# A change to a kernel

A Trainium2 kernel in raw Bass. Each change is traced through the code before it is run; then its result is given, and at the end why.

## The inputs

From the reference program:

~~~python
D_MODEL = 2048
BATCH = 1
SEQ = 256
DEPTH = 1
CHUNK = 64
D_MIX = D_MODEL
D_A = D_MIX // 2
D_B = D_MIX - D_A
GROUP_DIM = 64
N_GROUPS_A = D_A // GROUP_DIM
N_GROUPS_B = D_B // GROUP_DIM
CONV_A_WIDTH = 3
CONV_B_WIDTH = 31
D_IN = 3 * D_A + 2 * D_B
D_FF = 4 * D_MODEL
EPS = 1e-6
DEPTH_2 = 2
N_A_LAYERS = DEPTH_2 // 2
N_B_LAYERS = DEPTH_2 - N_A_LAYERS
RMS_EPS = 1e-6
E_A = D_MODEL
POOL_WINDOWS = (2, 4, 8, 16)
N_POOL_GROUPS = len(POOL_WINDOWS)
POOL_GROUP_DIM = E_A // N_POOL_GROUPS
HEAD_DIM = 128
HEADS_PER_GROUP = D_MODEL // HEAD_DIM
DILATED_PAIRS = ((128, 1), (512, 4), (2048, 16))
N_DIL_GROUPS = len(DILATED_PAIRS)
E_B = HEADS_PER_GROUP * HEAD_DIM
ROPE_THETA = 10000.0
NEG_INF = -1e30
_drawn_inputs = setup_inputs
def setup_inputs(seed=0):
    out = dict(first_inputs(seed))
    for name, value in second_inputs(seed + 1).items():
        if name != "x":
            out[name + "_2"] = value
    return out
def setup_inputs(seed=0):
    import zlib
    import numpy as np
    out = dict(_drawn_inputs(seed))
    spreads = {}
    factors = {'conv_b_bias': 2.733,
     'ln_b_gain': 5.51,
     'ln_b_bias': 6.906,
     'mix_post_gain': 3.548,
     'mlp_pre_gain': 4.074,
     'mlp_post_gain': 4.588,
     'norm_kv_2': 4.753,
     'norm_b_2': 4.571}
    for name, (base, spread) in spreads.items():
        noise = np.random.default_rng([zlib.crc32(name.encode()), seed]).standard_normal(out[name].shape)
        drawn = base * np.exp(spread * noise) if base else spread * noise
        out[name] = __import__('jax').numpy.asarray(drawn.astype(out[name].dtype))
    for name, factor in factors.items():
        out[name] = (out[name] * factor).astype(out[name].dtype)
    return out
~~~

## The kernel

This version passes the check below. Parts that the changes do not touch are left out, as marked.

~~~python
from contextlib import ExitStack
import numpy as np
import concourse.bass as bass
from concourse import mybir
from concourse.alu_op_type import AluOpType as ALU
F32 = mybir.dt.float32
F32R = mybir.dt.float32r
ACT = mybir.ActivationFunctionType
AX_X = mybir.AxisListType.X
P = 128
TOKENS = 256
HALVES = TOKENS // P
D = 2048
KT = D // P
# ... lines 15 to 20 left out
HEADS = D // P
GROUPS = 3
# ... lines 23 to 30 left out
RAW_SLOTS = 4
SPLIT_SLOTS = 8
NARROW = 256
WIDE = 512
SUPER = 1024
SUPERS = D_FF // SUPER
Z_TILES = SUPER // P
PIECES = [slice(c, c + WIDE) for c in range(0, D, WIDE)]
EARLY = 3
LATE = 1
# ... lines 41 to 52 left out
class Signal:
    def __init__(self, sem):
        self.sem = sem
        self.count = 0
        self.values = {}
        self.counted = False
    def inc(self, *events, by=1):
        self.count += by
        for event in events:
            self.values[event] = self.count
        return self.sem, by
    def at(self, event):
        return self.sem, self.values[event] if self.counted else 1
# ... lines 66 to 70 left out
class Aside:
# ... lines 72 to 75 left out
    def begin(self, steps):
        next(steps)
        self.left.append(steps)
    def step(self):
        while self.left:
            try:
                next(self.left[0])
                return
            except StopIteration:
                self.left.pop(0)
    def finish(self):
        while self.left:
            self.step()
def run_all(steps):
    for _ in steps:
        pass
class Job:
    def __init__(self, weight, first_tile, tiles, c0, wide):
# ... lines 94 to 102 left out
        self.count = len(self.units)
        self.direct = False
        self.id = self.at = self.last = self.pair = self.bank = self.before = self.freed = None
def build(nc, t, out):
    ctx = ExitStack()
    with ctx:
# ... lines 109 to 114 left out
        raw = sb("raw_weights", [P, RAW_SLOTS, UNIT])
        high = sb("weights_high", [P, SPLIT_SLOTS, UNIT], F32R)
        low = sb("weights_low", [P, SPLIT_SLOTS, UNIT], F32R)
# ... lines 118 to 139 left out
        raw_ready = [signal(f"raw_ready{i}") for i in range(RAW_SLOTS)]
# ... lines 141 to 155 left out
        high_done = signal("high_done")
# ... lines 157 to 171 left out
        low_done = signal("low_done")
# ... lines 173 to 200 left out
        mix_b = [j for i in range(pairs) for j in (parts_in[4][i], parts_in[3][i])]
# ... lines 202 to 205 left out
        up = [narrow_jobs(w_up, KT, s * SUPER, SUPER) for s in range(SUPERS)]
        down = [wide_jobs(w_down, s * Z_TILES, Z_TILES) for s in range(SUPERS)]
# ... lines 208 to 224 left out
        gates = narrow_jobs(w_in_b, KT, GROUPS * D, D)
        proj_b = wide_jobs(w_out_b)
        order = mix_b + mix_a + begun + ended + proj + up[0]
        for s in range(1, SUPERS):
            order += up[s] + down[s - 1]
        order += down[-1] + pool_u + [j for _, _, j in gates_and_groups] + proj_a
        order += vals + keys + [j for b in queries for j in b] + gates + proj_b
        for job in mix_b[2:] + mix_a + group_jobs:
# ... lines 233 to 236 left out
        for n, job in enumerate(order):
# ... lines 238 to 242 left out
            elif job is begun[2] or job in group_jobs:
# ... lines 244 to 251 left out
            job.before = [in_bank[bank] for bank in banks_of] if job not in ended else [None, None]
            for part, bank in enumerate(banks_of):
                in_bank[bank] = (job, part)
            job.freed = [(taken if job.wide else gathered, (job.id, part)) for part in (0, 1)]
        for job in ended + proj:
            job.freed = [(squared, (job.id, half)) for half in (0, 1)]
        for job in down[0] + vals:
            job.freed = [(kept, (job.id, half)) for half in (0, 1)]
        for i in range(pairs):
            if i > 0:
                mix_b[2 * i].freed = [(squashed, ("gate_b", i))]
                mix_b[2 * i + 1].freed = [(g_made, i)]
            mix_a[3 * i].freed = [(kept, ("c", i))]
            mix_a[3 * i + 1].freed = [(product, ("cv", i))]
            mix_a[3 * i + 2].freed = [(product, ("y_a", i))]
        for i, job in enumerate(group_jobs):
            job.freed = [(product, ("grp", i))]
# ... lines 269 to 316 left out
        def parts_of_x(buf, kts, halves):
            toks = slice(halves[0] * P, (halves[-1] + 1) * P)
            return bufs[buf][:, kts, 0, toks], bufs[buf][:, kts, 1, toks]
        BOTH = (0, 1)
# ... lines 321 to 335 left out
        def sync(e):
            issued = 0
            def loads(upto):
                nonlocal issued
                while issued <= min(upto, total - 1):
                    n, slot = issued, issued % RAW_SLOTS
                    src, k = units[n]
                    dst = raw[:, slot, :].rearrange("p (k n) -> p k n", k=k)
                    if n >= RAW_SLOTS:
                        e.wait_ge(*low_done.at(n - RAW_SLOTS))
                    e.dma_start(dst, src).then_inc(*raw_ready[slot].inc(n, by=16))
                    issued += 1
            def through(job):
                loads(job.last + SPLIT_SLOTS + RAW_SLOTS - 1)
# ... lines 350 to 354 left out
            loads(RAW_SLOTS - 1)
            e.dma_start(resid[:, 1, :], x_in[:, 1, :]).then_inc(*x_ready[1].inc("x", by=16))
            loads(SPLIT_SLOTS - 1)
# ... lines 358 to 365 left out
            loads(SPLIT_SLOTS + RAW_SLOTS - 2)
# ... lines 367 to 370 left out
            load_row(1, "mlp_pre", t["mlp_pre_gain"][0])
# ... lines 372 to 375 left out
            through(up[0][1])
            e.wait_ge(*taken.at((proj[-1].id, 1)))
            load_row(0, "mlp_post", t["mlp_post_gain"][0])
            e.wait_ge(*row_scaled.at(("up", 1, 3)))
            load_row(1, "norm_a", t["norm_a_2"][0])
# ... lines 381 to 388 left out
            through(gates[-2])
            e.wait_ge(*scored.at((HEADS - 1, 1)))
# ... lines 391 to 401 left out
        def tensor(e):
            aside = Aside()
            seen = set()
            def x_there(event):
                if event is not None and event not in seen:
                    seen.add(event)
                    e.wait_ge(*x_low.at(event))
            def bank_free(job, part):
                if job.before[part] is not None:
                    before, its = job.before[part]
                    freed, event = before.freed[its]
                    e.wait_ge(*freed.at(event))
            def direct_unit(job, buf, first, u, comes):
                n = job.at + u
                s = n % SPLIT_SLOTS
                wh = high[:, s, :].rearrange("p (k n) -> p k n", n=NARROW)
                wl = low[:, s, :].rearrange("p (k n) -> p k n", n=NARROW)
                o, x = of_job(job), bufs[buf]
                e.wait_ge(*low_done.at(n))
                if u == 0:
                    bank_free(job, 0)
                for k in range(job.per_unit):
                    kt = u * job.per_unit + k
                    for h in BOTH:
                        x_there(comes(first + kt, h))
# ... lines 427 to 432 left out
                                        stop=kt == job.tiles - 1 and f == 1)
                made.then_inc(*unit_used.inc(n))
            def narrow_unit(job, buf, first, u, halves, low_halves, comes):
                n = job.at + u
                s = n % SPLIT_SLOTS
                wh = high[:, s, :].rearrange("p (k n) -> p k n", n=NARROW)
                wl = low[:, s, :].rearrange("p (k n) -> p k n", n=NARROW)
# ... lines 440 to 446 stand in the diff
                        x_there(comes(first + kt, h))
                    opens = kt == 0 and halves[0] == 0
                    for f in range(2):
                        bank = 2 * job.pair + f
                        if opens:
                            bank_free(job, f)
                        o = banks[:, bank, :].rearrange("p (a n) -> p a n", a=2)
                        if len(halves) == 2:
                            o_both, rhs = banks[:, bank, :], x[:, first + kt, :, :].rearrange("p a n -> p (a n)")
                        else:
                            o_both, rhs = o[:, :, toks], x[:, first + kt, :, toks]
                        made = e.matmul(o_both, wh[:, k, f * P:(f + 1) * P], rhs, start=opens, stop=False)
                    for f in range(2 if low_halves else 0):
                        o = banks[:, 2 * job.pair + f, :].rearrange("p (a n) -> p a n", a=2)
                        made = e.matmul(o[:, 0, low_toks], wl[:, k, f * P:(f + 1) * P], x[:, first + kt, 0, low_toks],
                                        start=False, stop=kt == job.tiles - 1)
                if halves[-1] == 1:
                    made.then_inc(*unit_used.inc(n))
            def narrow(job, buf, comes, first=0):
                for u in range(job.count):
                    if job.direct:
                        direct_unit(job, buf, first, u, comes)
                    else:
# ... lines 470 to 482 stand in the diff
            def wide_unit(job, buf, first, u, half, opens, closes, comes):
                n = job.at + u
                s = n % SPLIT_SLOTS
                wh = high[:, s, :].rearrange("p (k n) -> p k n", n=WIDE)
                wl = low[:, s, :].rearrange("p (k n) -> p k n", n=WIDE)
                o, x = bank_at(2 * job.pair + half), bufs[buf]
                toks = slice(half * P, (half + 1) * P)
                if opens and u == 0:
                    bank_free(job, half)
                if half == 0:
                    e.wait_ge(*low_done.at(n))
                for k in range(job.per_unit):
                    kt = u * job.per_unit + k
                    x_there(comes(first + kt, half))
# ... lines 497 to 501 left out
            def wide(job, buf, comes, first=0, opens=True, closes=True):
                for u in range(job.count):
                    made = wide_unit(job, buf, first, u, 0, opens, closes, comes)
                    if u == job.count - 1:
                        made.then_inc(*unit_used.inc(("half", job.id)))
                    made = wide_unit(job, buf, first, u, 1, opens, closes, comes)
                    made.then_inc(*unit_used.inc(job.at + u))
                    aside.step()
            def wide_by_half(jobs, buf, comes, first, after_first):
                for half in range(HALVES):
                    for job in jobs:
                        for u in range(job.count):
                            made = wide_unit(job, buf, first, u, half, True, True, comes)
                            if half == 1:
                                made.then_inc(*unit_used.inc(job.at + u))
                                aside.step()
                            elif u == job.count - 1:
                                made.then_inc(*unit_used.inc(("half", job.id)))
                    if half == 0:
                        aside.begin(after_first())
            def turned(name, half, pause, each=1, before=None):
                for _ in range(pause):
                    yield
                n = wide_rows[:, half, :]
                for c in range(len(PIECES)):
                    e.wait_ge(*row_scaled.at((name, half, c)))
                    if before is not None:
                        x_there((*before, c))
                    for i in range(WIDE // P):
                        k = c * (WIDE // P) + i
                        made = e.transpose(aux[:, c, i * P:(i + 1) * P], n[:, k * P:(k + 1) * P], ident[:, :])
                    made.then_inc(*rows_turned.inc((name, half, c)))
                    if pause and (c + 1) % each == 0:
                        yield
            def by_four(name):
# ... lines 537 to 544 stand in the diff
                for j in range(TILES_A):
                    made = e.transpose(aux[:, 3, j * ROWS:(j + 1) * ROWS], staging[:, j * P:(j + 1) * P],
                                       ident[0:ROWS, 0:ROWS])
                made.then_inc(*features_turned.inc("features"))
            def mean_of(name, src, bank):
                for j in range(TILES_A):
                    made = e.matmul(aux[:, bank, 0:TOKENS], mean_ones[:, :], src[:, j, :],
                                    start=j == 0, stop=j == TILES_A - 1)
                made.then_inc(*averaged.inc(name))
            def layer_norm():
                for _ in range(3):
# ... lines 556 to 559 left out
                yield
                yield
                yield
                yield
                e.wait_ge(*centred_squared.at("all"))
                mean_of("square", squares, 1)
                yield
# ... lines 567 to 573 stand in the diff
                narrow(mix_b[2 * i + 1], "a", by_four("mix"))
                aside.add(convolve_pauses())
            aside.add(layer_norm())
            for job in mix_a:
                narrow(job, "a", by_four("mix"))
            def mixed_comes(k, h):
                return ("y_a", k // 2) if k < TILES_A else ("y_b", (k - TILES_A) // 2)
            for job in begun:
                if job.pair == 2:
                    x_there(("mix", 1, 2))
                    e.wait_ge(*features_made.at("features"))
                wide(job, "b", mixed_comes, 0, True, False)
            aside.finish()
            for job in ended:
                wide(job, "b", mixed_comes, TILES_A, False, True)
            def add_normed(name, half, pause):
                yield from turned(name, half, pause, 2)
            def first_rows():
# ... lines 592 to 594 left out
                yield from turned("up", 0, 7, 2)
            wide_by_half(proj, "b", mixed_comes, 0, first_rows)
            aside.finish()
            narrow_by_half(up[0][0:2], "a", by_four("up"), lambda: run_all(turned("up", 1, 0, before=("up", 0))))
            for job in up[0][2:]:
                narrow(job, "a", by_four("up"))
            def z_comes(s):
                return lambda k, h: ("z", s, (k % Z_TILES) // 2)
            for s in range(1, SUPERS):
                for job in up[s]:
                    narrow(job, "a", by_four("up"))
                for job in down[s - 1]:
                    wide(job, "b", z_comes(s - 1), ((s - 1) % 2) * Z_TILES)
            s, first = SUPERS - 1, ((SUPERS - 1) % 2) * Z_TILES
            for job in down[s][:-2]:
                wide(job, "b", z_comes(s), first)
            wide_by_half(down[s][-2:], "b", z_comes(s), first, lambda: turned("pool", 0, 7, 2, ("up", 1)))
            aside.finish()
            narrow_by_half(pool_u[0:2], "a", by_four("pool"),
                           lambda: run_all(turned("pool", 1, 0, before=("pool", 0))))
            for job in pool_u[2:]:
                narrow(job, "a", by_four("pool"))
            for kind, i, job in gates_and_groups:
                if kind == "gate":
                    narrow(job, "a", by_four("pool"))
# ... lines 620 to 625 left out
            wide_by_half(proj_a[-1:], "b", gated_comes, 0, lambda: turned("keys", 0, 3, 1, ("pool", 1)))
            aside.finish()
            def second_keys():
                run_all(turned("keys", 1, 0, before=("keys", 0)))
                yield
            wide_by_half(vals[0:1], "a", by_four("keys"), 0, second_keys)
            aside.finish()
            aside.begin(turned("queries", 0, 3, 2, ("keys", 1)))
            aside.begin(turned("queries", 1, 1, 2, ("queries", 0)))
            for job in vals[1:]:
                wide(job, "a", by_four("keys"))
            for job in keys:
                narrow(job, "a", by_four("keys"))
            heads_done = 0
            def attend(head):
# ... lines 641 to 647 stand in the diff
                        e.wait_ge(*rotated.at(("query", b, GROUPS - 1)))
                        if head == 0:
                            e.wait_ge(*rotated.at(("key", len(keys) - 1)))
                            x_there(("queries", 1, 3))
                        else:
                            x_there(("head", head - 1))
                            e.wait_ge(*softened.at(("masked", head - 1, 1)))
# ... lines 655 to 659 left out
                for _ in range(3):
# ... lines 661 to 667 left out
                for _ in range(1 if head < HEADS - 4 else 2):
# ... lines 669 to 680 left out
            for b in range(batches):
                for g, job in enumerate(queries[b]):
                    narrow(job, "b", by_four("queries"))
                    if g == 0 and b >= 2:
                        while heads_done < 2 * (b - 1):
                            aside.step()
                aside.add(attend(2 * b))
                aside.add(attend(2 * b + 1))
            for i, job in enumerate(gates):
                narrow(job, "b", by_four("queries"))
                while heads_done < 2 * (i + 1):
                    aside.step()
                if i == len(gates) - 2:
                    aside.finish()
# ... lines 695 to 701 left out
        def scalar(e):
# ... lines 703 to 705 left out
            def highs(upto):
                nonlocal highs_made
                while highs_made <= min(upto, total - 1):
                    n, r, s = highs_made, highs_made % RAW_SLOTS, highs_made % SPLIT_SLOTS
                    e.wait_ge(*raw_ready[r].at(n))
                    if n >= SPLIT_SLOTS:
                        e.wait_ge(*unit_used.at(n - SPLIT_SLOTS))
# ... lines 713 to 722 stand in the diff
                    s, event = part_free[pair]
                    e.wait_ge(*s.at(event))
            def part(job):
                e.wait_ge(*unit_used.at(job.last))
                part_there(job.pair)
                e.activation(part_of(job), pair_of(job)[:, :, TOKENS:2 * TOKENS], ACT.Copy).then_inc(
                    *part_copied.inc(job.id))
                part_free[job.pair] = (gathered, (job.id, 0))
            def squares_of(event, half, c, src, junk):
                e.activation(junk, src, ACT.Square, accum_out=sumsq[:, half, c:c + 1]).then_inc(*squared.inc(*event))
            def split(event, buf, kts, halves, src, scale=1.0):
                e.activation(parts_of_x(buf, kts, halves)[0], src, ACT.Copy, scale=scale).then_inc(*x_high.inc(event))
            def turned(name, half, buf, pause, each=1, free=None):
                for _ in range(pause):
                    yield
                for c in range(len(PIECES)):
                    e.wait_ge(*rows_turned.at((name, half, c)))
                    if free is not None and c == 0:
                        e.wait_ge(*unit_used.at(free))
                    split((name, half, c), buf, four(c), (half,), aux[:, c, :].rearrange("p (k n) -> p k n", n=P))
                    if pause and (c + 1) % each == 0:
                        yield
            e.dma_start(ident[:, :], t["c_ident"]).then_inc(*ident_ready.inc("ident", by=16))
            e.wait_ge(*consts_made.at("ones"))
            e.activation(rstd[:, 0:1], mean_ones[:, 0:1], ACT.Tanh).then_inc(*squashed.inc("table"))
            def squares_of_x(half):
                e.wait_ge(*x_ready[half].at("x"))
# ... lines 750 to 760 stand in the diff
            def layer_norm():
                for _ in range(3):
                    yield
                yield
                e.wait_ge(*layer_normed.at(("centred", 1)))
                e.activation(squares, conv, ACT.Square).then_inc(*centred_squared.inc("all"))
                yield
# ... lines 768 to 773 left out
                for i in range(pairs):
                    two = slice(2 * i, 2 * i + 2)
# ... lines 776 to 780 left out
                    e.activation(squares[:, two, :], conv[:, two, :], ACT.Tanh, scale=0.5).then_inc(
                        *squashed.inc(("y_b", i)))
                    e.wait_ge(*product.at(("y_b", i)))
                    split(("y_b", i), "b", slice(TILES_A + 2 * i, TILES_A + 2 * i + 2), BOTH, squares[:, two, :], 0.5)
                    yield
            def convolve(i):
                tiles = (2 * i, 2 * i + 1)
                e.wait_ge(*g_made.at(i))
                if i == 0:
                    e.wait_ge(*features_made.at("features"))
# ... lines 791 to 808 left out
            for i in range(pairs):
                gate, val = mix_b[2 * i:2 * i + 2]
# ... lines 811 to 824 left out
            for i in range(pairs):
# ... lines 826 to 832 left out
                for n in range(b_job.at, b_job.last + 1):
                    freed(n)
# ... lines 835 to 840 left out
                split(("y_a", i), "b", slice(2 * i, 2 * i + 2), BOTH, conv3)
            for job in begun:
                units_of(job)
            aside.finish()
# ... lines 845 to 858 left out
            after = proj[0].at + SPLIT_SLOTS
            take_normed(3, proj[0], 0)
            highs(after)
            sums_of_squares("up", 0)
            highs(after + 2)
            run_all(turned("up", 0, "a", 0, 1, mix_a[-1].last))
            highs(after + 5)
            take_normed(3, proj[0], 1)
            highs(after + 6)
            sums_of_squares("up", 1)
            highs(after + 7)
            run_all(turned("up", 1, "a", 0))
            def take_up(s, c, free):
                job, k = up[s][c], (s % 2) * Z_TILES + 2 * c
# ... lines 873 to 876 left out
                split(("z", s, c), "b", slice(k, k + 2), BOTH, value_of(job))
            def take_down(s, c, half):
                job, dst = down[s][c], wide_rows[:, half, PIECES[c]]
# ... lines 880 to 882 left out
                if s == SUPERS - 1:
                    e.wait_ge(*taken.at((job.id, half)))
                    part_there(half)
                    squares_of([("down", half, c)], half, c, dst, partial[:, half, :])
                    part_free[half] = (squared, ("down", half, c))
            for c in range(len(up[0])):
                units_of(up[0][c])
                take_up(0, c, proj[-1].last)
            for s in range(1, SUPERS):
                for c, job in enumerate(up[s]):
                    units_of(job)
                    take_up(s, c, down[s - 2][-1].last if s > 1 else proj[-1].last)
                for c, job in enumerate(down[s - 1]):
# ... lines 896 to 899 left out
            for c in range(2):
                units_of(down[s][c])
                take_down(s, c, 0)
                take_down(s, c, 1)
            after = down[s][2].at + SPLIT_SLOTS
            take_down(s, 2, 0)
            take_down(s, 3, 0)
            highs(after)
            sums_of_squares("pool", 0)
            highs(after + 2)
            run_all(turned("pool", 0, "a", 0, 1, up[s][-1].last))
            highs(after + 5)
            take_down(s, 2, 1)
            take_down(s, 3, 1)
            highs(after + 6)
            sums_of_squares("pool", 1)
            highs(after + 7)
            run_all(turned("pool", 1, "a", 0))
            for i, job in enumerate(pool_u):
# ... lines 919 to 926 left out
                if j == jobs_g - 1:
                    e.wait_ge(*pooled.at(("early", g)))
                    if g == 0:
                        e.wait_ge(*unit_used.at(down[-1][-1].last))
                    other = sum_a if (POOL_WINDOWS[g].bit_length() - 1) % 2 == 0 else sum_b
                    split(("pooled", g), "b", slice(g * tiles_g, (g + 1) * tiles_g), BOTH, other[:, :, POOL_PAD:])
            for kind, i, job in gates_and_groups:
                units_of(job)
                if kind == "group":
                    if i % jobs_g == jobs_g - 1:
                        g = i // jobs_g
                        e.wait_ge(*product.at(("grp", i)))
                        split(("grp", g), "b", slice(g * tiles_g, (g + 1) * tiles_g), BOTH,
# ... lines 940 to 961 left out
            aside.begin(turned("keys", 0, "a", 2, 1, pool_gate[-1].last))
            units_of(proj_a[-1])
            take_added("x_a", 3, 1)
            aside.finish()
            run_all(turned("keys", 1, "a", 0))
# ... lines 967 to 975 left out
            for half in range(HALVES):
                aside.begin(turned("queries", half, "b", 1 if half else 3, 2, proj_a[-1].last))
            for n in range(vals[1].at, vals[1].last + 1):
                freed(n)
                if n == vals[1].at + 5:
                    aside.finish()
                    keep_vals(0)
            keep_vals(1)
            for c in range(2, len(vals)):
                units_of(vals[c])
                keep_vals(c)
            for i in range(len(keys)):
                units_of(keys[i])
                part(keys[i])
                part_free[keys[i].pair] = (rotated, ("key", i))
# ... lines 991 to 997 stand in the diff
                    e.wait_ge(*softened.at(("negated", head, half)))
                    e.activation(e_buf[:, own, :], e_buf[:, own, :], ACT.Exp, bias=st[:, 1:2],
                                 accum_out=st[:, 2:3]).then_inc(*exped.inc((head, half)))
                for half, own in enumerate(blocks_of):
                    st, w = soft[:, half, :], e3[:, own, 0, :]
                    e.wait_ge(*softened.at(("summed", head, half)))
                    e.activation(w, w, ACT.Copy, scale=st[:, 3:4]).then_inc(*weighed.inc((head, half)))
                for _ in range(3):
# ... lines 1006 to 1012 left out
                for _ in range(1 if head < HEADS - 4 else 2):
# ... lines 1014 to 1017 left out
                split(("head", head), "a", slice(head, head + 1), BOTH, aux[:, 0:1, 0:TOKENS])
                yield
                heads_done += 1
            for b in range(batches):
                for g, job in enumerate(queries[b]):
                    units_of(job)
                    if g == 0 and b >= 2:
                        while heads_done < 2 * (b - 1):
                            aside.step()
                    part(job)
                    part_free[job.pair] = (rotated, ("query", b, g))
# ... lines 1029 to 1038 stand in the diff
                split(("gate", i), "a", slice(2 * i, 2 * i + 2), BOTH, value_of(job), 0.5)
                part_free[job.pair] = (product, ("gate", i))
                if i == len(gates) - 2:
                    aside.finish()
            def final_norm(half):
                e.wait_ge(*rstd_made.at(("final", half)))
                for c in range(2):
# ... lines 1046 to 1058 left out
        def vector(e):
            aside = Aside()
            value_free = [None, None]
            lows_made = 0
            def lows(upto):
                nonlocal lows_made
                while lows_made <= min(upto, total - 1):
                    n, r, s = lows_made, lows_made % RAW_SLOTS, lows_made % SPLIT_SLOTS
                    e.wait_ge(*high_done.at(n))
                    e.tensor_tensor(low[:, s, :], raw[:, r, :], high[:, s, :].bitcast(F32),
# ... lines 1069 to 1078 stand in the diff
                if value_free[job.pair] is not None:
                    s, event = value_free[job.pair]
                    e.wait_ge(*s.at(event))
                e.tensor_tensor(value_of(job), pair_of(job)[:, :, 0:TOKENS], part_of(job), ALU.add).then_inc(
                    *gathered.inc((job.id, 0), (job.id, 1)))
            def split(event, buf, kts, halves, src, scale=1.0):
                hi, lo = parts_of_x(buf, kts, halves)
                e.wait_ge(*x_high.at(event))
# ... lines 1087 to 1106 left out
            def turned(name, half, buf, pause, each=1):
                for _ in range(pause):
                    yield
                for c in range(len(PIECES)):
                    split((name, half, c), buf, four(c), (half,), aux[:, c, :].rearrange("p (k n) -> p k n", n=P))
                    if pause and (c + 1) % each == 0:
                        yield
            e.memset(eps[:, :], EPS).then_inc(*consts_made.inc("eps"))
            e.memset(mean_ones[:, :], 1.0 / D_A).then_inc(*consts_made.inc("ones"))
            e.wait_ge(*squashed.at("table"))
            mean_squares("mix", 0, ("mix", 0, 3))
            scale_rows("mix", 0, 0, "mix_pre")
# ... lines 1119 to 1129 stand in the diff
                for k in range(1, TAPS_OUT + 1):
                    for f in range(2):
                        j = 2 * i + f
                        if pauses_before(k, f):
                            yield
                        if k == 1:
                            e.wait_ge(*conv_begun.at(j))
# ... lines 1137 to 1144 left out
                    e.tensor_tensor(conv[:, two, :], conv[:, two, :], products_of(k), ALU.add).then_inc(
                        *conv_b_done.inc(("sum", i, k)))
                yield
            def layer_norm():
                for _ in range(3):
# ... lines 1150 to 1164 left out
                for i in range(pairs):
                    two = slice(2 * i, 2 * i + 2)
                    e.tensor_tensor(conv[:, two, :], conv[:, two, :], inv_twice, ALU.mult).then_inc(
                        *layer_normed.inc(("scaled", i)))
                    e.wait_ge(*squashed.at(("y_b", i)))
                    e.scalar_tensor_tensor(squares[:, two, :], squares[:, two, :], 1.0, conv[:, two, :],
                                           ALU.add, ALU.mult).then_inc(*product.inc(("y_b", i)))
                    e.wait_ge(*product.at(("y_b", i)))
                    split(("y_b", i), "b", slice(TILES_A + 2 * i, TILES_A + 2 * i + 2), BOTH, squares[:, two, :], 0.5)
                    yield
            for i in range(pairs):
                gate, val = mix_b[2 * i:2 * i + 2]
                units_of(gate)
                if i == 0:
                    e.wait_ge(*features_turned.at("features"))
                    f = aux[:, 3, 0:TILES_A * ROWS].rearrange("p (a b) -> p a b", a=TILES_A)
                    for lo, hi, scale in ((ROW_CONV_B, ROW_CONV_A, 0.5), (ROW_CONV_A, ROW_SCALE, 1.0),
                                          (ROW_SCALE, ROWS, 0.5)):
                        e.tensor_scalar(feature[:, :, lo:hi], f[:, :, lo:hi], scale, None, ALU.mult).then_inc(
                            *features_made.inc("features"))
                    e.wait_ge(*row_scaled.at(("mix", 1, 3)))
# ... lines 1186 to 1201 left out
            for i in range(pairs):
# ... lines 1203 to 1224 left out
                split(("y_a", i), "b", slice(2 * i, 2 * i + 2), BOTH, conv3)
            for job in begun:
                units_of(job)
            aside.finish()
# ... lines 1229 to 1239 left out
            def add_normed(name, half, gain, summed, meanwhile):
                n, h = wide_rows[:, half, :], resid[:, half, :]
                mean_squares((name, "post"), half, summed)
                lows(meanwhile[0])
                e.wait_ge(*rstd_made.at(((name, "post"), half)))
                for c, cols in enumerate(PIECES):
                    e.scalar_tensor_tensor(h[:, cols], n[:, cols], rstd[:, half:half + 1], h[:, cols],
                                           ALU.mult, ALU.add).then_inc(*residual_added.inc((name, half, c)))
                lows(meanwhile[1])
                mean_squares(name, half, (name, half, 3))
                lows(meanwhile[2])
                scale_rows(name, half, 1, gain)
            def first_rows_split(name, after):
                for c, n in enumerate((after + 2, after + 2, after + 3, after + 3)):
                    split((name, 0, c), "a", four(c), (0,), aux[:, c, :].rearrange("p (k n) -> p k n", n=P))
                    lows(n)
            after = proj[0].at + SPLIT_SLOTS
            take_normed(3, proj[0], 0)
# ... lines 1258 to 1264 stand in the diff
                gather(job)
                v = value_of(job)
                e.wait_ge(*gathered.at((job.id, 0)))
                e.scalar_tensor_tensor(v, v, 0.0, v, ALU.max, ALU.mult).then_inc(*product.inc(("z", s, c)))
                e.wait_ge(*product.at(("z", s, c)))
                split(("z", s, c), "b", slice(k, k + 2), BOTH, v)
                value_free[job.pair] = (x_low, ("z", s, c))
            def add_down(s, c, half):
                job, dst = down[s][c], wide_rows[:, half, PIECES[c]]
                if s > 0:
                    e.wait_ge(*unit_used.at(("half", job.id) if half == 0 else job.last))
                    before = down[s - 1][c]
                    freed, event = before.freed[half]
                    e.wait_ge(*freed.at(event))
                    e.tensor_tensor(dst, dst, banks[:, 2 * job.pair + half, :], ALU.add).then_inc(
                        *taken.inc((job.id, half)))
            def take_down(s, c, half, added=False):
# ... lines 1282 to 1284 left out
                if s == SUPERS - 1:
                    e.wait_ge(*squared.at(("down", half, c)))
                    e.wait_ge(*row_ready[0].at("mlp_post"))
                    e.tensor_tensor(dst, dst, rows[0][:, PIECES[c]], ALU.mult).then_inc(
                        *product.inc(("down", half, c)))
            for c in range(len(up[0])):
                units_of(up[0][c])
                take_up(0, c)
            for s in range(1, SUPERS):
                for c, job in enumerate(up[s]):
                    units_of(job)
                    take_up(s, c)
                for c, job in enumerate(down[s - 1]):
# ... lines 1298 to 1301 left out
            for c in range(2):
                units_of(down[s][c])
                take_down(s, c, 0)
                take_down(s, c, 1)
            after = down[s][2].at + SPLIT_SLOTS
            take_down(s, 2, 0)
            take_down(s, 3, 0)
            e.wait_ge(*product.at(("down", 0, 3)))
            add_normed("pool", 0, "norm_a", ("down", 0, 3), (after - 1, after, after + 1))
            add_down(s, 2, 1)
            first_rows_split("pool", after)
# ... lines 1313 to 1319 stand in the diff
                e.wait_ge(*kept.at(("u", (g + 1) * jobs_g - 1)))
                if g:
                    e.wait_ge(*x_low.at(("pooled", g - 1)))
                while shift < window:
                    dst = spare[0]
                    e.tensor_tensor(dst[:, :, POOL_PAD:], src[:, :, POOL_PAD:],
                                    src[:, :, POOL_PAD - shift:POOL_PAD - shift + TOKENS], ALU.add).then_inc(
# ... lines 1327 to 1342 left out
                split(("pooled", g), "b", slice(g * tiles_g, (g + 1) * tiles_g), BOTH, other[:, :, POOL_PAD:])
# ... lines 1344 to 1355 left out
            for kind, i, job in gates_and_groups:
                units_of(job)
                if kind == "group":
# ... lines 1359 to 1363 left out
                    if i % jobs_g == jobs_g - 1:
                        g = i // jobs_g
                        split(("grp", g), "b", slice(g * tiles_g, (g + 1) * tiles_g), BOTH,
# ... lines 1367 to 1378 left out
            def norm_keys(half, pause):
# ... lines 1380 to 1383 left out
                yield from turned("keys", half, "a", pause)
# ... lines 1385 to 1389 left out
            aside.begin(norm_keys(0, 2))
            units_of(proj_a[-1])
            take_added(proj_a[-1], 3, 1)
            aside.finish()
# ... lines 1394 to 1402 left out
            def norm_queries(half, pause):
# ... lines 1404 to 1409 left out
                yield from turned("queries", half, "b", pause, 2)
            e.wait_ge(*const_ready.at("consts"))
            run_all(norm_keys(1, 0))
            units_of(vals[0])
            for half in range(HALVES):
                aside.begin(norm_queries(half, 1 if half else 3))
            for job in vals[1:]:
                units_of(job)
            e.wait_ge(*spilled[0].at("x"))
            e.wait_ge(*spilled[1].at("x"))
            e.wait_ge(*row_scaled.at(("queries", 1, 3)))
            for i in range(len(keys)):
                units_of(keys[i])
                gather(keys[i])
                rotate(("key", i), keys[i], key_t[:, 2 * i:2 * i + 2, :])
# ... lines 1425 to 1431 stand in the diff
                    e.wait_ge(*scored.at((head, half)))
                    if head:
                        e.wait_ge(*weights_turned.at(head - 1))
                    e.scalar_tensor_tensor(e_buf[:, own, :], ps, SCORE_SCALE, mask, ALU.mult, ALU.add).then_inc(
                        *softened.inc(("masked", head, half)))
                    e.wait_ge(*softened.at(("masked", head, half)))
                    e.tensor_reduce(st[:, 0:1], e_buf[:, own, :], mybir.AxisListType.XY, ALU.max).then_inc(
# ... lines 1439 to 1451 left out
                for _ in range(3):
                    yield
                for _ in range(1 if head < HEADS - 4 else 2):
                    yield
                split(("head", head), "a", slice(head, head + 1), BOTH, aux[:, 0:1, 0:TOKENS])
                yield
                heads_done += 1
            for b in range(batches):
                for g, job in enumerate(queries[b]):
                    units_of(job)
                    if g == 0 and b >= 2:
                        while heads_done < 2 * (b - 1):
                            aside.step()
                    gather(job)
                    if b >= 2:
                        e.wait_ge(*scored.at((2 * (b - 2) + 1, 1)))
                    rotate(("query", b, g), job, query_t[:, b % 2, g, :, :])
# ... lines 1469 to 1478 stand in the diff
                e.wait_ge(*product.at(("silu", i)))
                e.wait_ge(*x_low.at(("head", 2 * i + 1)))
                e.tensor_tensor(part, act_a[:, k, 0, :].bitcast(F32), act_a[:, k, 1, :].bitcast(F32),
                                ALU.add).then_inc(*product.inc(("whole", i)))
                e.wait_ge(*product.at(("whole", i)))
                e.tensor_tensor(v, v, part, ALU.mult).then_inc(*product.inc(("gate", i)))
                e.wait_ge(*product.at(("gate", i)))
                split(("gate", i), "a", k, BOTH, v, 0.5)
                value_free[job.pair] = (x_low, ("gate", i))
                if i == len(gates) - 2:
                    aside.finish()
# ... lines 1490 to 1505 left out
            e.wait_ge(*attended.at(HEADS - 1))
# ... lines 1507 to 1515 left out
        def gpsimd(e):
            e.memset(minus_half[:, :], -0.5).then_inc(*half_made.inc("half"))
            e.wait_ge(*half_made.at("half"))
            for name, half in (("mix", 0), ("mix", 1), (("up", "post"), 0), ("up", 0), (("up", "post"), 1), ("up", 1),
# ... lines 1520 to 1526 left out
        for s in signals:
            s.count, s.counted = 0, True
# ... lines 1529 to 1571 left out
~~~

## The check

Each version is built for the chip and then run in the instruction-level simulator with its race detector on. The run must end, and the outputs must be finite and agree with the reference within bounds. A version can fail by a data race, a semaphore race, a deadlock, NaN or inf, wrong values, a read of memory that it has not written, or a refusal by the build. The simulator fills memory that was never written with NaN and refuses most reads of bytes that still belong to an earlier tile.

## Change 1, to the kernel above

~~~diff
--- before.py
+++ after.py
@@ -440,7 +440,7 @@
                 x = bufs[buf]
                 toks = slice(halves[0] * P, (halves[-1] + 1) * P)
                 low_toks = slice(low_halves[0] * P, (low_halves[-1] + 1) * P) if low_halves else None
-                e.wait_ge(*low_done.at(n))
+                e.wait_ge(*(low_done.at(n) if low_halves else high_done.at(n)))
                 for k in range(job.per_unit):
                     kt = u * job.per_unit + k
                     for h in sorted(set(halves) | set(low_halves)):
@@ -470,13 +470,16 @@
                         narrow_unit(job, buf, first, u, BOTH, BOTH, comes)
                     aside.step()
             def narrow_by_half(two, buf, comes, between, after=None):
+                def low_later(job, u):
+                    return job is two[1] or u >= job.count - LATE
                 for job in two:
                     for u in range(job.count):
-                        narrow_unit(job, buf, 0, u, (0,), () if u >= job.count - LATE else (0,), comes)
+                        narrow_unit(job, buf, 0, u, (0,), () if low_later(job, u) else (0,), comes)
+                        aside.step()
                 between()
                 for job in two:
                     for u in range(job.count):
-                        narrow_unit(job, buf, 0, u, (1,), BOTH if u >= job.count - LATE else (1,), comes)
+                        narrow_unit(job, buf, 0, u, (1,), BOTH if low_later(job, u) else (1,), comes)
                         aside.step()
                     if after is not None and job is two[0]:
                         after()
@@ -537,8 +540,6 @@
                 return lambda k, h: (name, h, k // 4)
             e.wait_ge(*ident_ready.at("ident"))
             run_all(turned("mix", 0, 1))
-            def second_half_of_x():
-                run_all(turned("mix", 1, 0, before=("mix", 0)))
             def features():
                 e.wait_ge(*vectors_ready.at("vectors"))
                 x_there(("mix", 1, 3))
@@ -567,7 +568,8 @@
                 yield
                 for _ in range(pairs):
                     yield
-            narrow_by_half(mix_b[0:2], "a", by_four("mix"), second_half_of_x, features)
+            aside.begin(turned("mix", 1, 7, 4, ("mix", 0)))
+            narrow_by_half(mix_b[0:2], "a", by_four("mix"), aside.finish, features)
             aside.add(convolve_pauses())
             for i in range(1, pairs):
                 narrow(mix_b[2 * i], "a", by_four("mix"))
@@ -641,7 +643,7 @@
                 nonlocal heads_done
                 b, j = head // 2, head % 2
                 q = query_t[:, b % 2, :, j, :]
-                for _ in range(2 if j == 0 else 1 if head >= HEADS - 4 else 0):
+                for _ in range(0 if j else 2):
                     yield
                 for half in range(HALVES):
                     if half == 0:
@@ -713,10 +715,11 @@
                     e.activation(high[:, s, :], raw[:, r, :], ACT.Copy).then_inc(*high_done.inc(n))
                     highs_made += 1
             def freed(n):
-                aside.step()
                 highs(n + SPLIT_SLOTS)
-            def units_of(job):
+            def units_of(job, stepped=False):
                 for n in range(job.at, job.last + 1):
+                    if not stepped or n > job.at:
+                        aside.step()
                     freed(n)
             def part_there(pair):
                 if part_free[pair] is not None:
@@ -750,11 +753,10 @@
                 for c, cols in enumerate(PIECES):
                     squares_of([("mix", half, c)], half, c, resid[:, half, cols], wide_rows[:, half, cols])
             squares_of_x(0)
-            highs(1)
+            highs(0)
             for n, _ in enumerate(turned("mix", 0, "a", 1)):
                 if n > 0:
-                    highs(n)
-            highs(SPLIT_SLOTS - 3)
+                    highs(min(n, RAW_SLOTS - 1))
             squares_of_x(1)
             highs(SPLIT_SLOTS - 1)
             run_all(turned("mix", 1, "a", 0))
@@ -991,7 +993,7 @@
             heads_done = 0
             def attend(head):
                 nonlocal heads_done
-                for _ in range(2 if head % 2 == 0 else 1 if head >= HEADS - 4 else 0):
+                for _ in range(0 if head % 2 else 2):
                     yield
                 for half, own in enumerate(blocks_of):
                     st = soft[:, half, :]
@@ -1029,10 +1031,12 @@
                 aside.add(attend(2 * b))
                 aside.add(attend(2 * b + 1))
             for i, job in enumerate(gates):
-                units_of(job)
+                units_of(job, stepped=0 < i < len(gates) - 1)
                 while heads_done < 2 * (i + 1):
                     aside.step()
                 part(job)
+                if i < len(gates) - 2:
+                    aside.step()
                 e.wait_ge(*gathered.at((job.id, 0)))
                 e.activation(part_of(job), value_of(job), ACT.Tanh, scale=0.5).then_inc(*squashed.inc(("gate", i)))
                 e.wait_ge(*product.at(("gate", i)))
@@ -1069,10 +1073,11 @@
                                     ALU.subtract).then_inc(*low_done.inc(n))
                     lows_made += 1
             def freed(n):
-                aside.step()
                 lows(n + SPLIT_SLOTS)
-            def units_of(job):
+            def units_of(job, stepped=False):
                 for n in range(job.at, job.last + 1):
+                    if not stepped or n > job.at:
+                        aside.step()
                     freed(n)
             def gather(job):
                 e.wait_ge(*part_copied.at(job.id))
@@ -1119,11 +1124,9 @@
             for n, _ in enumerate(turned("mix", 0, "a", 1)):
                 if n > 0:
                     lows(n - 1)
-            lows(SPLIT_SLOTS - 3)
             mean_squares("mix", 1, ("mix", 1, 3))
-            lows(SPLIT_SLOTS - 2)
             scale_rows("mix", 1, 0, "mix_pre")
-            lows(SPLIT_SLOTS - 1)
+            lows(RAW_SLOTS)
             run_all(turned("mix", 1, "a", 0))
             def convolve(i):
                 two = slice(2 * i, 2 * i + 2)
@@ -1258,7 +1261,7 @@
             add_normed("up", 0, "mlp_pre", ("o", 3, 0), (after - 1, after, after + 1))
             first_rows_split("up", after)
             take_normed(3, proj[0], 1)
-            add_normed("up", 1, "mlp_pre", ("o", 3, 1), (after + 5, after + 6, after + 7))
+            add_normed("up", 1, "mlp_pre", ("o", 3, 1), (after + 4, after + 5, after + 5))
             run_all(turned("up", 1, "a", 0))
             def take_up(s, c):
                 job, k = up[s][c], (s % 2) * Z_TILES + 2 * c
@@ -1313,7 +1316,7 @@
             take_down(s, 2, 1, added=True)
             take_down(s, 3, 1)
             e.wait_ge(*product.at(("down", 1, 3)))
-            add_normed("pool", 1, "norm_a", ("down", 1, 3), (after + 5, after + 6, after + 7))
+            add_normed("pool", 1, "norm_a", ("down", 1, 3), (after + 4, after + 5, after + 5))
             run_all(turned("pool", 1, "a", 0))
             def window_means(g, window):
                 src, shift, spare = u_buf, 1, [sum_a, sum_b]
@@ -1425,7 +1428,7 @@
             heads_done = 0
             def attend(head):
                 nonlocal heads_done
-                for _ in range(2 if head % 2 == 0 else 1 if head >= HEADS - 4 else 0):
+                for _ in range(0 if head % 2 else 2):
                     yield
                 for half, own in enumerate(blocks_of):
                     ps, mask, st = aux[:, own, 0:GROUPS * P], masks[:, 1 - half:2, :], soft[:, half, :]
@@ -1469,10 +1472,12 @@
                 aside.add(attend(2 * b))
                 aside.add(attend(2 * b + 1))
             for i, job in enumerate(gates):
-                units_of(job)
+                units_of(job, stepped=0 < i < len(gates) - 1)
                 while heads_done < 2 * (i + 1):
                     aside.step()
                 gather(job)
+                if i < len(gates) - 2:
+                    aside.step()
                 v, part, k = value_of(job), part_of(job), slice(2 * i, 2 * i + 2)
                 e.wait_ge(*squashed.at(("gate", i)))
                 e.scalar_tensor_tensor(v, part, 1.0, v, ALU.add, ALU.mult).then_inc(*product.inc(("silu", i)))
~~~

### Trace

1. The hunks, in order.
- `narrow_unit`: the weight wait becomes `high_done` when `low_halves` is empty.
- `narrow_by_half`: job `two[1]` defers all its low products to the second pass. The first pass also calls `aside.step()`.
- Mix start on tensor: the turn of x's half 1 (`aux`, `row_scaled`, `x_low`) becomes an aside with pause 7, each 4.
- `attend` on tensor, scalar and vector: pauses become `0 if j else 2` or the same by `head % 2`.
- Scalar and vector `freed`: `aside.step()` moves out of `freed` into `units_of`, which gains `stepped`.
- Scalar and vector prologue: different `highs`/`lows` limits (`raw`, `high`, `low` slots).
- `gates` loops: `stepped=...` and one extra step after `part` or `gather`.
- `add_normed("up", 1)` and `("pool", 1)`: limits +5,+6,+7 become +4,+5,+5.

2. Does `narrow_unit` read weights before they exist? With empty `low_halves`, `for f in range(2 if low_halves else 0)` issues no `wl` matmul, so only `wh` is read, and `high_done.at(n)` covers it. In the second pass `low_later` units pass BOTH, wait on `low_done`, and only then increment `unit_used`. High slot n%8 is rewritten only after `unit_used.at(n - SPLIT_SLOTS)`. The access is ordered.

3. Do the PSUM sums survive the deferral? For `two[1]`, unit 0 opens each bank at `kt == 0 and halves[0] == 0` with start=True. The second pass writes half 1 with start=False, overwriting because its bits are clear, then adds both halves' low products to columns whose bits are set. `stop` has no effect on the data by the Trainium skill's PSUM page. The sums are complete.

4. Does the mix prologue lock? `begin` consumes pause 1 of 7. After "up" + 7, two narrow jobs appear to be 8 units. The six steps after units 0 to 5 consume pauses 2 to 7, and the step after unit 6 issues c=0..3. Those need `row_scaled(("mix",1,c))` and `x_low(("mix",0,c))`.
- Scalar: `highs(0)`, then 1, 2, 3, 3, then `squares_of_x(1)`, then `highs(7)`.
- Vector: `lows(0..3)`, `mean_squares`, `scale_rows`, `lows(4)`, then the turn.
- Raw load 7 needs `low_done.at(3)`, which precedes vector's wait for half 1.
- PE's units 3 to 6 need only `high_done` up to 6.

Every wait in the printed lines is met, and `aux[:, c]` is rewritten only after `x_there(("mix",0,c))`.

5. Do the smaller `meanwhile` limits starve PE? With `after = proj[0].at + 8`, PE's first pass needs low 0 to 2 and high 3 to 7 relative to `after`. `first_rows_split` reaches `after+3`, so raw load `after+7` can go out; scalar then makes high `after+7` before `turned("up", 1, ...)`. Vector's `lows(after+5)` needs high `after+5`, which scalar makes before its `take_normed`. The later `units_of(up[0][0])` makes lows 6 and 7 before it waits for high `after+8`. This closes; the "pool" pair has the same numbers.

6. Which callers used `freed` directly and so lose their step? Two are printed on scalar: `for n in range(b_job.at, b_job.last + 1): freed(n)`, whose surroundings are left out, and the `vals[1]` loop, which is printed whole:
`freed(n)` / `if n == vals[1].at + 5: aside.finish(); keep_vals(0)`.
Neither is altered by a hunk. After the change `freed(n)` is only `highs(n + SPLIT_SLOTS)`.

7. Run the `vals[1]` loop on tensor, with A = `vals[1].at`. `aside.begin(turned("queries", 0, 3, 2, ("keys", 1)))` consumes pause 1 of 3. The second `begin` consumes the only pause of half 1. `wide` increments `unit_used` for each unit and then steps:
- after unit A: pause 2; after A+1: pause 3;
- after A+2: transposes c=0,1 of half 0; after A+3: c=2,3;
- after A+4: the first generator ends and is popped, and `step` goes on into half 1, c=0, where `x_there(("queries", 0, 0))` waits on `x_low`.

PE does not issue unit A+5 until that wait is met.

8. Who produces `x_low` for `("queries", 0, 0)`? Vector's `split`, after `e.wait_ge(*x_high.at(event))`. Who produces that `x_high`? Scalar's `turned("queries", 0, "b", 3, 2, ...)`, held in scalar's aside. `begin` there ran only pause 1 of 3. Before the change `freed(A)` and `freed(A+1)` stepped the remaining pauses and `freed(A+2)` reached the first splits. Now nothing in the loop steps until `aside.finish()`, which stands after `freed(A+5)`.

9. Can scalar get past `freed(A+5)`? It calls `highs(A+13)`. The loop for n = A+13 has `e.wait_ge(*unit_used.at(n - SPLIT_SLOTS))`, that is `unit_used.at(A+5)`. Could an earlier left-out `highs` have made it ahead? Any making of high A+13 carries the same wait, so it cannot precede PE's unit A+5. PE's unit A+5 stands behind `x_there(("queries", 0, 0))`. The cycle is: scalar waits for PE unit A+5; PE waits for `x_low(queries,0,0)`; vector waits for `x_high(queries,0,0)`; scalar would write it only after its wait.

10. Does another event satisfy the `unit_used` count? Its increments are all on PE, in program order; the `("half", job.id)` increment of `vals[1]` comes only at its last unit. Values are counted in that order, so the threshold for A+5 is not reached early. Vector cannot break the cycle either: its norm of queries stops in the same `split`. It may stop the raw supply sooner, since loads need `low_done`, but that is still a hang.

11. The remaining places. In the `b_job` loop scalar's layer-norm and convolve asides also lose steps, so a similar stall could come sooner there; lines 826 to 832 and 835 to 840 are left out and decide it. The `attend` and `gates` step shifts are mirrored between scalar and vector, while tensor's gates loop steps through `narrow`; these come after the stall.

12. Forecast: weights, PSUM sums and both half-turn starts hold in the printed code. The step removed from `freed` leaves scalar's queries turn unstarted while PE requires it before unit A+5, and scalar requires unit A+5 first. That circular wait does not depend on timing, so the run is expected to stop for ever, at the latest in `vals[1]`.

Verdict before the run: it deadlocks (chance of passing: 4 in 100).

### Result

The version deadlocked.

~~~text
DeadlockException: Deadlock detected!
simulate(): machine quiescent with 26 timeline(s) still parked — deadlock:
  core 0 I-162: parked on SemWait { wait: SyncWait { sync_type: semaphore, id: 138, ant_name: Some("low_done"), wait_mode: sem_ge_imm, wait_value: Some(49), wait_reg: None }, receive_overhead_ns: 0 }
  core 0 I-1783: parked on SemWait { wait: SyncWait { sync_type: semaphore, id: 151, ant_name: Some("product"), wait_mode: sem_ge_imm, wait_value: Some(2), wait_reg: None }, receive_overhead_ns: 8 }
  core 0 I-5138: parked on SemWait { wait: SyncWait { sync_type: semaphore, id: 127, ant_name: Some("conv_begun"), wait_mode: sem_ge_imm, wait_value: Some(7), wait_reg: None }, receive_overhead_ns: 7 }
[cut]
~~~

## Why change 1 failed

Another version passed the same check. Against the failing version:

~~~diff
--- before.py
+++ after.py
@@ -714,13 +714,13 @@
                         e.wait_ge(*unit_used.at(n - SPLIT_SLOTS))
                     e.activation(high[:, s, :], raw[:, r, :], ACT.Copy).then_inc(*high_done.inc(n))
                     highs_made += 1
-            def freed(n):
+            def freed(n, stepped=False):
+                if not stepped:
+                    aside.step()
                 highs(n + SPLIT_SLOTS)
             def units_of(job, stepped=False):
                 for n in range(job.at, job.last + 1):
-                    if not stepped or n > job.at:
-                        aside.step()
-                    freed(n)
+                    freed(n, stepped and n == job.at)
             def part_there(pair):
                 if part_free[pair] is not None:
                     s, event = part_free[pair]
@@ -1072,13 +1072,13 @@
                     e.tensor_tensor(low[:, s, :], raw[:, r, :], high[:, s, :].bitcast(F32),
                                     ALU.subtract).then_inc(*low_done.inc(n))
                     lows_made += 1
-            def freed(n):
+            def freed(n, stepped=False):
+                if not stepped:
+                    aside.step()
                 lows(n + SPLIT_SLOTS)
             def units_of(job, stepped=False):
                 for n in range(job.at, job.last + 1):
-                    if not stepped or n > job.at:
-                        aside.step()
-                    freed(n)
+                    freed(n, stepped and n == job.at)
             def gather(job):
                 e.wait_ge(*part_copied.at(job.id))
                 if value_free[job.pair] is not None:
~~~

The change takes `aside.step()` out of `freed` and puts it into `units_of`, but scalar code also calls `freed` directly. One such caller is the mix_a loop `for n in range(b_job.at, b_job.last + 1):` / `freed(n)`, which now only calls `highs(n + SPLIT_SLOTS)` and no longer advances scalar's aside, where `convolve` stands.

Vector's aside went on to its wait `conv_begun.at(j)`. The parked value 7 is j = 4, the first tile of pair i = 2.

Likely the wait on `product` at 2 is scalar's main code waiting for `("y_a", 0)`, the second `product` event after `("cv", 0)`. Scalar then waits for vector's main code, while vector, inside its aside, waits for scalar's `convolve`. With vector stopped, `low_done` never reaches 49. The incrementing lines and the engine of each id are left out.

The first hunk of the repair puts the step back into `freed`, before `highs`, with an exemption for `stepped` jobs. This cures the cause. The second does the same on vector, where no direct caller is printed. In the passing kernel the same loops stood under a `freed` that stepped.

The rule is from the code: a generator in an aside advances only when `begin`, `step` or `finish` runs it. The waits are real semaphore waits, so a chip would hang too (not run).

The trace in hindsight. The forecast was right. Step 6 decided it: direct callers of `freed` lose their step. The cycle of steps 7 to 10 in `vals[1]` holds on recount (each `begin` consumes one pause, five steps after units A to A+4, stall before unit A+5) but was not reached. The parked `conv_begun` shows that the stall came in the mix part, as step 11 left open and step 12 allowed with "at the latest". Step 11 rested on left-out lines. The repaired version passes, which supports steps 2 to 5 for the simulator and clears the `vals[1]` cycle, since `freed` steps there again.

To carry over. When a side effect such as an `aside.step()` is moved from a helper into one of its callers, list every other direct caller of the helper and check whether another engine waits on the work that those calls used to advance.
